# A change to a kernel

A Trainium2 kernel in raw Bass. Each change is traced through the code before it is run; then its result is given, and at the end why.

## The inputs

From the reference program:

~~~python
D_MODEL = 1024
BATCH = 1
SEQ = 256
DEPTH = 2
N_HEADS = 8
N_KV_HEADS = 2
HEAD_DIM = 64
Q_PER_KV = N_HEADS // N_KV_HEADS
ATTN_WIDTH = N_HEADS * HEAD_DIM
KV_WIDTH = N_KV_HEADS * HEAD_DIM
N_BRANCH = 3
CMP_LEN = 32
CMP_STRIDE = 16
CMP_HIDDEN = 128
SEL_LEN = 64
SEL_TOPK = 16
N_LOCAL_SEL = 2
WINDOW = 512
Q_BLOCK = 64
CONV_WIDTH = D_MODEL // 2
CONV_KERNEL = 31
MIX_WIDTH = ATTN_WIDTH + CONV_WIDTH
IN_WIDTH = ATTN_WIDTH + 6 * KV_WIDTH + N_HEADS * N_BRANCH + 2 * CONV_WIDTH
ROPE_THETA = 500000.0
ROPE_DIM = HEAD_DIM // 4
D_FF = 7 * D_MODEL // 2
N_EXPERTS = 8
TOP_K = 2
MOE_BLOCK = 128
EPS = 1e-6
MEM_LEN = 256
MLA_HEADS = 6
MLA_NOPE = 64
MLA_ROPE = 32
MLA_V = 64
MLA_Q_RANK = 256
MLA_KV_RANK = 128
ROPE_THETA_2 = 10000.0
DIFF_HEADS = 6
DIFF_HD = 32
MOBA_HEADS = 4
MOBA_HD = 64
MOBA_BLOCK = 256
MOBA_TOPK = 3
MOBA_Q_CHUNK = 32
Q_BLOCK_2 = 128
CROSS_HEADS = 4
CROSS_HD = D_MODEL // CROSS_HEADS
D_FF_2 = 4 * D_MODEL
NEG = -1e30
N_ALIBI = DIFF_HEADS + MOBA_HEADS
def setup_inputs(seed=0):
    out = dict(first_inputs(seed))
    for name, value in second_inputs(seed + 1).items():
        if name != "x":
            out[name + "_2"] = value
    return out
def setup_inputs(seed=0):
    import zlib
    import numpy as np
    out = dict(_drawn_inputs(seed))
    spreads = {}
    factors = {'q_norm_g': 4.873,
     'k_norm_g': 3.84,
     'cmp_pos_k': 6.464,
     'attn_norm_2': 4.487,
     'mla_q_norm_2': 8.0,
     'mla_kv_norm_2': 8.0,
     'diff_lambda_q1_2': 5.278,
     'diff_lambda_k1_2': 8.0,
     'diff_sub_norm_2': 7.083,
     'cross_norm_2': 8.0,
     'mem_norm_2': 8.0,
     'mlp_norm_2': 2.89,
     'final_norm_2': 2.845}
    for name, (base, spread) in spreads.items():
        noise = np.random.default_rng([zlib.crc32(name.encode()), seed]).standard_normal(out[name].shape)
        drawn = base * np.exp(spread * noise) if base else spread * noise
        out[name] = jnp.asarray(drawn.astype(out[name].dtype))
    for name, factor in factors.items():
        out[name] = (out[name] * factor).astype(out[name].dtype)
    return out
~~~

## The kernel

This version passes the check below. Parts that the changes do not touch are left out, as marked.

~~~python
from contextlib import ExitStack
import numpy as np
import concourse.bass as bass
from concourse import mybir
F32 = mybir.dt.float32
F32R = mybir.dt.float32r
I32 = mybir.dt.int32
U32 = mybir.dt.uint32
ALU = mybir.AluOpType
ACT = mybir.ActivationFunctionType
AX = mybir.AxisListType.X
P = 128
S = 256
T = S // P
# ... lines 15 to 20 left out
HEADS, KV_HEADS, HD = 8, 2, 64
QPK = HEADS // KV_HEADS
ATTN_W = HEADS * HD
CMP_LEN, CMP_STRIDE, CMP_HID = 32, 16, 128
CMP_COLS = 32
NCMP = (S - CMP_LEN) // CMP_STRIDE + 1
# ... lines 27 to 35 left out
LIN1 = 19
# ... lines 37 to 39 left out
Q0, KCMP0, VCMP0, KSLC0, VSLC0, KWIN0, VWIN0, GATE0, GLU_A0, GLU_G0 = (
# ... lines 41 to 76 left out
def build(nc, a, out):
    ctx = ExitStack()
    with ctx:
# ... lines 80 to 90 left out
        HTh = sb("HTh", [P, KC, S], F32R)
        HTl = sb("HTl", [P, KC, S], F32R)
        proj_at = nc.sbuf_base
        proj = sb("proj", [P, T, IN2])
# ... lines 95 to 105 left out
        before = sb("before", [P, P])
# ... lines 107 to 109 left out
        cvalid = sb("cvalid", [P, T])
# ... lines 111 to 139 left out
        kc_sb = sb("kc_sb", [16, 4, HD])
# ... lines 141 to 198 left out
        lin_full = sem("lin_full")
        lin_out = sem("lin_out")
# ... lines 201 to 229 left out
        conv_w_ok = sem("conv_w_ok")
# ... lines 231 to 283 left out
        def col1(layer, name, n=1, off=0):
            c = layer * C1W + C1[name] + off
            return cols[:, c:c + n]
        def col2(layer, name, n=1, off=0):
# ... lines 288 to 290 left out
        def raw_slot(r, k, n, rows=P):
# ... lines 292 to 296 left out
        def unit(t, kl, scores, bias, scale, values, dv, end, dst, kbs=None, needs=0, one=True):
# ... lines 298 to 320 left out
        def nsa_units():
            out_ = []
            for br, jt in NSA_ORDER:
                j, t = jt
                heads = [(g, 2 * j + i) for g in range(KV_HEADS) for i in range(2)]
                q = [QT[64 * g:64 * g + HD, i, tok(t)] for g, i in heads]
                if br == 0:
                    kl, kbs, needs = NCMP, [NCMP], 3
                    key = [kcT[64 * g:64 * g + HD, 0:NCMP] for g, _ in heads]
                    val = [[kc_sb[0:NCMP, 2 + g, :]] for g, _ in heads]
                    bias = ("shared", cmask[:, t, 0:NCMP])
                else:
                    kl, kbs, needs = (t + 1) * P, None, 0
                    key = [QT[64 * g:64 * g + HD, 3 + br, 0:kl] for g, _ in heads]
                    v0 = (0, VSLC0, VWIN0)[br]
                    val = [[proj[:, kb, v0 + g * HD:v0 + g * HD + HD] for kb in range(t + 1)] for g, _ in heads]
                    bias = ("shared", causal[:, S - kl:])
                sc = [[pair] for pair in zip(q, key)]
                out_.append(unit(t, kl, sc, bias, HD ** -0.5, val, HD, ("nsa", br, j), None, kbs, needs))
            return out_
# ... lines 341 to 356 left out
        def diff_units(layer):
            out_ = []
            for ha, hb in ((0, 2), (1, 3), (4, 5)):
                for t in range(T):
# ... lines 361 to 363 left out
                    for k in range(2):
                        for h in (ha, hb):
                            r, slot = (64 * (h % 2) + k * DIFF_D, h // 2) if h < 4 else (k * DIFF_D, h - 2)
                            sc.append([(QT[r:r + DIFF_D, slot, tok(t)], QT[r:r + DIFF_D, 4 + slot, 0:kl])])
                            val.append([proj[:, kb, DV0 + h * 64:DV0 + h * 64 + 64] for kb in range(t + 1)])
                            slopes.append(-SLOPES[h] / scale)
                    dst = heads_of(H[:, t, 384:768], DIFF_H)[:, ha:hb + 1:hb - ha, :]
                    out_.append(unit(t, kl, sc, ("slopes", dist[:, t, 0:kl], slopes), scale, val, 64, ("diff", layer), dst))
            return out_
        def moba_units():
            out_ = []
            for t in range(T):
# ... lines 376 to 378 left out
                for h in order:
                    r = 64 * (h % 2)
                    sc.append([(QT[r:r + 64, 8 + h // 2, tok(t)], QT[r:r + 64, 10 + h // 2, 0:kl])])
                    val.append([proj[:, kb, MV0 + h * 64:MV0 + h * 64 + 64] for kb in range(t + 1)])
# ... lines 383 to 385 left out
                out_.append(unit(t, kl, sc, bias, scale, val, 64, ("plain",), dst, needs=4))
            return out_
        def cross_units():
            out_ = []
            for g in range(2):
                for t in range(T):
                    hs = (2 * g, 2 * g + 1)
                    sc = [[(CQT8[:, 2 * h + c, tok(t)], CKT8[:, 2 * h + c, :]) for c in range(2)] for h in hs]
                    val = [[proj[:, kb, D + h * CROSS_D:D + (h + 1) * CROSS_D] for kb in range(2)] for h in hs]
                    dst = heads_of(H[:, t, 2 * g * CROSS_D:2 * (g + 1) * CROSS_D], 2)
                    out_.append(unit(t, S, sc, None, CROSS_D ** -0.5, val, CROSS_D, ("plain",), dst, needs=2 * g, one=False))
            return out_
        def heads_batch(src, base, width, n_heads, dst0, dst=None):
            out_ = []
            for h in range(0, n_heads, 2):
# ... lines 401 to 404 left out
                out_.append((srcs, target[0:width, dst0 + h:dst0 + h + k, :], None))
            return out_
        t_conv = []
        for c in range(0, CC, 2):
            t_conv.append(([proj[:, t, GLU_A0 + (c + i) * P:GLU_A0 + (c + i + 1) * P]
                            for i in range(2) for t in range(T)],
                           CT[:, c:c + 2, TAPS - 1:TAPS - 1 + S], None))
        t_cmp = []
        for v, c0 in enumerate((KCMP0, VCMP0)):
            srcs = [proj[:, t, c0 + g * HD:c0 + g * HD + HD] for g in range(2) for t in range(T)]
# ... lines 415 to 421 stand in the diff
        MIX_ORDER = (3, 2, 0, 1)
        t_mixed, t_mixed_lo = ([b[k] for k in MIX_ORDER] for b in (t_mix2, t_mix2_lo))
        t_cross_q, t_cross_k = heads_batch(CQ, 0, P, 8, 0, CQT8), heads_batch(proj, 0, P, 8, 0, CKT8)
        cross_extras = {0: t_cross_q[2:4]}
        def chunks_batch(chunks, slot, rows=P):
            return ([c for chunk in chunks for c in chunk], QT[0:rows, slot:slot + len(chunks), :], None)
        def plain_chunk(src, c0, n=P):
            return [src[:, t, c0:c0 + n] for t in range(T)]
        t_nsa = [chunks_batch([plain_chunk(proj, c0), plain_chunk(proj, c1)], slot)
                 for slot, c0, c1 in ((0, Q0, Q0 + P), (2, Q0 + 2 * P, Q0 + 3 * P), (4, KSLC0, KWIN0))]
        t_diff = []
        for c0, slot in ((DQ0, 0), (DK0, 4)):
            t_diff.append(chunks_batch([plain_chunk(proj, c0), plain_chunk(proj, c0 + P)], slot))
            t_diff.append(chunks_batch([plain_chunk(proj, c0 + 256, 64), plain_chunk(proj, c0 + 320, 64)], slot + 2, 64))
        t_moba = [chunks_batch([plain_chunk(proj, c0 + P * b) for b in range(2)], slot)
                  for c0, slot in ((MQ0, 8), (MK0, 10))]
        qn, kn = ([plain_chunk(src, P * b) for b in range(3)] for src in (proj, H))
# ... lines 439 to 443 left out
        def t_latent(layer):
            return [([proj[:, t, k * P:k * P + P] for t in range(T)], CQT[:, k:k + 1, :],
# ... lines 446 to 450 left out
        def plan():
            c = Count()
            def split(size, done=None):
# ... lines 454 to 456 left out
                raw_of.append(c.raw)
                size_of.append(size)
                pe_done.append(done)
                c.raw += 1
            def linear(widths):
                for n in widths:
                    split(HALF * n)
                    c.lin += T
                    split(HALF * n, (lin_full, c.lin))
# ... lines 466 to 474 left out
                c.hid += 2 * chunks
                c.down += chunks
            for layer in range(LAYERS):
                linear([n for _, n in IN1_BLOCKS[0:4]])
                cmp_raw.append(c.raw)
                c.raw += 2
                c.lin += 1
                linear([IN1_BLOCKS[4][1]])
                c.lin += 1 + 3
                linear([512])
                conv_raw.append(c.raw)
                c.raw += CC
                linear([512])
                if layer == 0:
                    ffn(J1, 2)
            before_moe = len(raw_of)
            c.lin += 2
            for layer in range(LAYERS):
                for k, (_, n) in enumerate(IN2_BLOCKS):
# ... lines 494 to 522 left out
        def _(sp):
# ... lines 524 to 526 left out
            def load(src, k, n, rows=P):
# ... lines 528 to 530 left out
                elif r >= RING:
                    sp.wait_ge(*users[r - RING])
                sp.dma_start(raw_slot(r, k, n, rows), src).then_inc(w_ld[r % RING], 16)
# ... lines 534 to 670 left out
        def _(pool):
# ... lines 672 to 697 left out
            for tile, v in ((mean_w, 1.0 / CONV_CH), (before, 1.0),
                            (causal, 0.0), (cmask, 0.0), (cvalid, 1.0), (mhalf, -0.5), (st, 1.0), (ang, 0.0),
                            (posf, 0.0), (kc_sb, 0.0)):
# ... lines 701 to 716 left out
            pool.affine_select(out=cvalid[:, 0:1], in_=cvalid[:, 0:1], compare_op=ALU.is_ge, fill=0.0,
# ... lines 718 to 720 left out
            pool.wait_ge(const_ok, CONST_OK)
            for layer in range(LAYERS):
                row_power(0)
                power(T * HEADS, T * 2 * KV_HEADS)
                pool.wait_ge(taps_out, 1)
                power(2)
                pool.wait_ge(lin_full, layer * LIN1 + 11)
                conv_weights(layer, CONV_ORDER)
                power(T)
                row_power(0)
            pool.memset(dispT[:].bitcast(F32), 0.0).then_inc(zeroed, 1)
            for t in range(T):
                pool.wait_ge(e_gu, t + 1)
# ... lines 734 to 745 left out
        def _(pe):
# ... lines 747 to 753 left out
            def plain(k, n, rows=P):
                pe.wait_ge(w_ld[c.raw % RING], 16 * (c.raw // RING + 1))
                c.raw += 1
                return raw_slot(c.raw - 1, k, n, rows)
# ... lines 758 to 762 left out
            def lin_bank():
                if c.lin >= 4:
                    pe.wait_ge(lin_out, c.lin - 3)
                c.lin += 1
                return 4 + (c.lin - 1) % 4
            def linear(n, late=None, mid=None, after_tile=None, halves=(0, 1), ready=None):
                banks = [lin_bank() for _ in range(T)]
                for step, half in enumerate(halves):
# ... lines 771 to 773 left out
                    for t in range(T):
                        normed(half, t)
                        for i in range(HALF):
# ... lines 777 to 779 left out
                            mm = product(PS[:, banks[t], 0:n], HTh[:, kc, tok(t)], HTl[:, kc, tok(t)], w,
                                         (slice(None), i), (step, i) == (0, 0), (step, i) == (1, HALF - 1))
                        if step == 1:
                            mm.then_inc(lin_full, 1)
# ... lines 784 to 789 left out
            def linear_by_tile(n, between):
                banks = [lin_bank() for _ in range(T)]
                w = [None, None]
                for t in range(T):
                    for half in range(2):
# ... lines 795 to 801 left out
                        if half == 1:
                            mm.then_inc(lin_full, 1)
# ... lines 804 to 807 left out
            def linear_plain(lhs, k, n_all, n):
                w = plain(k, n_all)
                for c0 in range(0, n_all, n):
                    for t in range(T):
# ... lines 812 to 815 left out
                        mm.then_inc(lin_full, 1)
            def turn(batches):
                for srcs, dst, gain in batches:
# ... lines 819 to 821 left out
                    for s in srcs:
                        rows, width = s.shape[0], s.shape[1]
# ... lines 824 to 853 left out
            def added(n):
                pe.wait_ge(lin_out, n)
# ... lines 856 to 862 left out
            def rows(n=1):
                c.misc += n
                pe.wait_ge(rows_ready, c.misc)
            def attention(units, extras={}, tail=None, amid={}):
# ... lines 867 to 869 left out
                def scores(i):
                    u, un = u0 + i, units[i]
                    if i < 2:
                        pe.wait_ge(turn_out, c.turn)
                    if un["needs"]:
                        pe.wait_ge(pt_out, extra[un["needs"] - 1] + 1)
                    if u >= 2:
                        pe.wait_ge(sm_ready, u - 1)
                    at = places(un)
                    half = len(at) // 2
                    for pair in zip(range(half), range(half, 2 * half)) if at[half] == 2 else [(m,) for m in range(len(at))]:
                        for k in range(len(un["scores"][0])):
                            for m in pair:
                                q, key = un["scores"][m][k]
                                mm = pe.matmul(PS[:, 2 * (u % 2) + at[m] // 2, (at[m] % 2) * S:(at[m] % 2) * S + un["kl"]],
                                               q, key, start=(k == 0), stop=(k == len(un["scores"][m]) - 1))
                    mm.then_inc(sc_full, 1)
                def probs(i, before_turns=None):
                    u, un = u0 + i, units[i]
                    pe.wait_ge(o_out if un["end"][0] == "nsa" else p_ready, u + 1)
                    for kb, size in enumerate(un["kbs"]):
# ... lines 891 to 893 left out
                        for m in range(len(un["scores"])):
# ... lines 895 to 897 left out
                    before_x = sum(len(extras.get(k, ())) for k in range(i))
                    if before_turns and i in before_turns:
                        before_turns[i]()
                    for x, (srcs, dst, _) in zip(extra[before_x:], extras.get(i, ())):
                        pe.wait_ge(pt_out, x - 1)
                        for k, s in enumerate(srcs):
                            rows, width = s.shape[0], s.shape[1]
                            mm = pe.transpose(PS[0:width, 4 + x % 2, k * P:k * P + rows], s, ident[0:rows, 0:rows])
                        mm.then_inc(pt_full, 1)
                def values_turned(i):
                    u, un = u0 + i, units[i]
# ... lines 909 to 922 left out
                def values(i):
                    u, un = u0 + i, units[i]
                    if un["end"][0] == "nsa":
# ... lines 926 to 929 left out
                    elif u >= 2:
# ... lines 931 to 937 left out
                    mm.then_inc(o_full, 1)
                def begin():
                    for i in range(2):
# ... lines 941 to 949 stand in the diff
                            probs(i - 1, before_turns)
                        if (i, 1) in amid:
                            amid[i, 1]()
                        if i == n and tail:
                            tail[1](u0 + tail[0])
                        if i >= 2:
                            values(i - 2)
                        if (i, 2) in amid:
                            amid[i, 2]()
                    if not tail:
                        pe.wait_ge(o_out, u0 + n)
                return begin, finish
# ... lines 962 to 1034 left out
            def moe(x0):
# ... lines 1036 to 1059 left out
                router(1, HTl, EXPERTS).then_inc(lin_full, 1)
                unread(3)
                pe.wait_ge(lin_out, c.lin)
# ... lines 1063 to 1066 left out
                mm.then_inc(lin_full, 1)
# ... lines 1068 to 1205 left out
            def first_linear(n):
                banks = [lin_bank() for _ in range(T)]
                for half in range(2):
# ... lines 1209 to 1211 left out
                    for t in range(T):
                        normed(half, t)
                        for i in range(HALF):
# ... lines 1215 to 1217 left out
                            elif t == 0:
                                pe.wait_ge(w_lo, half + 1)
                            mm = product(PS[:, banks[t], 0:n], HTh[:, kc, tok(t)], HTl[:, kc, tok(t)], w,
# ... lines 1221 to 1225 left out
                        if half == 1:
                            mm.then_inc(lin_full, 1)
# ... lines 1228 to 1238 left out
            for layer in range(LAYERS):
# ... lines 1240 to 1247 left out
                def compress(bank):
# ... lines 1249 to 1251 left out
                    for v in range(2):
                        r = cmp_raw[layer] + v
                        pe.wait_ge(w_ld[r % RING], 16 * (r // RING + 1))
                        w.append(raw_slot(r, CMP_STRIDE, CMP_HID))
# ... lines 1256 to 1260 left out
                                           w[v][:, l, :], start=(step == 0), stop=(step == steps - 1))
                    mm.then_inc(lin_full, 1)
                n = IN1_BLOCKS[4][1]
# ... lines 1264 to 1270 stand in the diff
                        mm = product(PS[:, banks[t], 0:n], HTh[:, kc, tok(t)], HTl[:, kc, tok(t)], w,
                                     (slice(None), i), kc == 0, kc == KC - 1)
                    return mm
# ... lines 1274 to 1289 left out
                def channel_mean():
                    lin_bank()
# ... lines 1292 to 1294 left out
                    mm.then_inc(lin_full, 1)
                def channel_var():
                    lin_bank()
# ... lines 1298 to 1302 left out
                    mm.then_inc(lin_full, 1)
                def channel_scale():
                    lin_bank()
                    pe.wait_ge(ln_diag, layer + 1)
                    mm = pe.matmul(ln_mean, ones[:], diag[:].rearrange("p t s -> p (t s)"), start=True, stop=True)
                    mm.then_inc(lin_full, 1)
                amid = {at: (lambda part=part: conv(*part)) for at, part in CONV_SLICES.items()}
                u0 = c.unit
                amid[9, 2] = channel_mean
                amid[11, 1] = channel_var
                amid[12, 2] = channel_scale
                begin, finish = attention(nsa_units(), nsa_extras, amid=amid)
# ... lines 1315 to 1332 stand in the diff
                    for g in range(2):
# ... lines 1334 to 1340 stand in the diff
                tiles = (1, 0) if banks[0] == 7 else (0, 1)
                for step, ks in enumerate(MIX1_ORDER):
                    for t in tiles:
                        if banks[t] == 6:
                            pe.wait_ge(lin_out, ln_done)
                        pe.wait_ge(mix_lo, 2 * layer + (2 if banks[t] == 7 else step + 1))
                        for kc in ks:
                            mm = product(PS[:, banks[t], :], HTh[:, kc, tok(t)], HTl[:, kc, tok(t)], w,
# ... lines 1349 to 1352 left out
                for t in range(T):
                    for i in range(HALF):
                        mm = product(PS[:, banks[t], :], HTh[:, HALF + i, tok(t)], HTl[:, HALF + i, tok(t)], w,
                                     (slice(None), i), False, i == HALF - 1)
                    mm.then_inc(lin_full, 1)
# ... lines 1358 to 1363 left out
            for layer in range(LAYERS):
# ... lines 1365 to 1370 left out
                rows()
# ... lines 1372 to 1376 left out
                def mixed(n):
                    rows()
# ... lines 1379 to 1388 left out
                def last_block(t, half):
# ... lines 1390 to 1399 left out
                    if half == 1:
                        mm.then_inc(lin_full, 1)
# ... lines 1402 to 1410 left out
                begin, finish = attention(diff_units(layer) + moba_units() + mla_units(), mix_extras, (8, mixed), amid)
                begin()
                linear_plain(lambda kc, t: CQT[:, 2, tok(t)], 1, 768, 384)
                finish(drained=bank_6)
# ... lines 1415 to 1425 left out
                begin, finish = attention(cross_units(), cross_extras,
# ... lines 1427 to 1435 left out
        def _(act):
# ... lines 1437 to 1474 left out
            def take(dst, func=ACT.Copy, n=None, rows=P, more=None, scale=1.0):
                c.lin += 1
                act.wait_ge(lin_full, c.lin)
                bank = 4 + (c.lin - 1) % 4
                width = n or dst.shape[-1]
                if more:
                    d2, f2, o2 = more
                    act.activation(dst, PS[0:rows, bank, 0:width], func, scale=scale)
                    return act.activation(d2, PS[0:rows, bank, o2:o2 + d2.shape[-1]], f2, scale=scale).then_inc(lin_out, 1)
                return act.activation(dst, PS[0:rows, bank, 0:width], func, scale=scale).then_inc(lin_out, 1)
# ... lines 1485 to 1495 left out
            def block_rows(layer):
                for v in range(2):
                    act.wait_ge(turned, c.turn + 1)
                    src = PS[0:HD, c.turn % 4, :].rearrange("p (g s) -> p g s", g=2)
                    for r in range(2):
                        rows = slice(64 * r, 64 * r + HD)
                        for h in range(2):
                            ins = act.activation(
                                kblk[rows, v, 8 * h:8 * h + 8, 0:2 * NCMP].rearrange("p l (g n) -> p l g n", g=2),
# ... lines 1505 to 1509 left out
                for r in range(2):
                    ins = act.activation(kblk[64 * r:64 * r + HD, :, :, 2 * NCMP:],
                                         cpos[:, layer, :, r::2].unsqueeze(3).to_broadcast([HD, 2, CMP_STRIDE, 2]), ACT.Copy)
                ins.then_inc(blk_ready, 1)
            def attention(units, extras={}, meanwhile={}, ahead_of={}):
                u0, n = c.unit, len(units)
                first, extra, c.pt = pt_order(units, extras, c.pt)
                c.unit += n
                def exps(i):
                    u, un = u0 + i, units[i]
                    act.wait_ge(sm_ready, u + 1)
                    if u >= 4:
                        act.wait_ge(o_out, u - 3)
                    for m in range(len(un["scores"])):
                        row = SM[:, u % 2, m, 0:un["kl"]]
                        ins = act.activation(row, row, ACT.Exp, bias=nb[:, u % 2, m:m + 1], scale=un["scale"],
                                             accum_out=sums[:, u % 4, m:m + 1])
                    ins.then_inc(p_ready, 1)
                def copies(i):
                    u, un = u0 + i, units[i]
                    k = len(un["scores"])
                    for kb, size in enumerate(un["kbs"]):
                        x = first[i] + kb
                        act.wait_ge(pt_full, x + 1)
                        if u >= 2:
                            act.wait_ge(o_full, u - 1)
                        act.activation(PT[0:size, u % 2, kb, 0:k, :],
                                       PS[0:size, 4 + x % 2, 0:k * P].rearrange("p (m s) -> p m s", m=k),
                                       ACT.Copy).then_inc(pt_out, 1)
                    before_x = sum(len(extras.get(k, ())) for k in range(i))
                    for x, (srcs, dst, _) in zip(extra[before_x:], extras.get(i, ())):
                        act.wait_ge(pt_full, x + 1)
# ... lines 1542 to 1547 stand in the diff
                    if i in ahead_of:
                        ahead_of[i]()
                    if i < n:
                        exps(i)
                    if i in meanwhile:
                        meanwhile[i]()
                    if i == 1:
                        copies(0)
# ... lines 1556 to 1604 left out
            def moe(gains):
                base, raw = before_moe, raw_of[before_moe - 1] + 1
                act.wait_ge(lin_out, c.lin)
# ... lines 1608 to 1692 left out
            def two_heads(t, c0):
                return proj[:, t, c0:c0 + 2 * (VSLC0 - KSLC0)].rearrange("p (a b) -> p a b", a=2)[:, :, 0:KV_HEADS * HD]
            for layer in range(LAYERS):
# ... lines 1696 to 1705 left out
                for k, (c0, n) in enumerate(IN1_BLOCKS[0:4]):
# ... lines 1707 to 1710 left out
                    elif k == 3:
                        block_rows(layer)
                    elif k == 1 and layer == 0:
# ... lines 1714 to 1719 left out
                    for t in range(T):
                        rs_t = row_rs[:, 0, t:t + 1]
                        if k == 3:
                            take(proj[:, t, c0:c0 + n], ACT.Sigmoid, scale=rs_t)
                            continue
                        c.lin += 1
                        act.wait_ge(lin_full, c.lin)
                        src = PS[:, 4 + (c.lin - 1) % 4, :]
                        if k == 0:
                            act.activation(proj[:, t, 0:ATTN_W].rearrange("p (q g d) -> p g q d", g=KV_HEADS, q=QPK),
                                           src.rearrange("p (g q d) -> p g q d", g=KV_HEADS, q=QPK),
                                           ACT.Copy, scale=rs_t).then_inc(lin_out, 1)
                        elif k == 1:
                            act.activation(proj[:, t, KCMP0:KCMP0 + 256], src[:, 0:256], ACT.Copy, scale=rs_t)
                            act.activation(two_heads(t, KSLC0), src[:, 256:512].rearrange("p (a b) -> p a b", a=2),
                                           ACT.Copy, scale=rs_t).then_inc(lin_out, 1)
                        else:
                            act.activation(two_heads(t, KWIN0), src[:, 0:256].rearrange("p (a b) -> p a b", a=2),
                                           ACT.Copy, scale=rs_t)
                            act.activation(proj[:, t, GATE0:GATE0 + 24], src[:, 256:280], ACT.Sigmoid,
                                           scale=rs_t).then_inc(lin_out, 1)
                act.activation(hid[:, 0, 0:8], ident[:, 0:8], ACT.Gelu_apprx_tanh)
                c.piece += 1
                ahead()
                take(hid_rows_sb)
# ... lines 1745 to 1751 stand in the diff
                c.turn += 1
                act.activation(rs[:, 40:48], ident[:, 0:8], ACT.Exp)
                u0 = c.unit
# ... lines 1755 to 1762 stand in the diff
                for k in range(CC):
                    act.activation(Y[:, k, :], Y[:, k, :], ACT.Silu, bias=col1(layer, "lnb", 1, k),
                                   scale=col1(layer, "lng", 1, k)).then_inc(mixT_hi, 1)
# ... lines 1766 to 1774 left out
            for layer in range(LAYERS):
# ... lines 1776 to 1779 left out
                def take_block(k):
                    c0, n = IN2_BLOCKS[k]
                    for t in range(T):
                        take(proj[:, t, c0:c0 + n], scale=row_rs[:, 0, t:t + 1])
                def take_last(t):
                    c0, n = IN2_BLOCKS[4]
                    c.lin += 1
                    act.wait_ge(lin_full, c.lin)
                    act.activation(proj[:, t, c0:c0 + n], PS[:, 6, 0:n], ACT.Copy,
                                   scale=row_rs[:, 0, t:t + 1]).then_inc(lin_out, 1)
                def take_heads(parts, width):
                    for half in range(2):
                        for t in range(T):
                            c.lin += 1
                            act.wait_ge(lin_full, c.lin)
# ... lines 1795 to 1800 left out
                            ins.then_inc(lin_out, 1)
# ... lines 1802 to 1804 left out
                for k in range(4):
# ... lines 1806 to 1812 left out
                    elif k == 2:
# ... lines 1814 to 1858 left out
        def _(dve):
# ... lines 1860 to 1862 left out
            def seq(ins):
                done[0] += 1
                ins.then_inc(dve_seq, 1)
                dve.wait_ge(dve_seq, done[0])
# ... lines 1867 to 1916 left out
            def bank_of():
                c.lin += 1
                dve.wait_ge(lin_full, c.lin)
                return 4 + (c.lin - 1) % 4
            def add_out(gains):
                c.piece += 2
                ahead()
                for n in range(2):
                    for t in range(T):
                        bank = bank_of()
                        row = X[:, t, n * 512:n * 512 + 512]
                        dve.tensor_tensor(row, PS[:, bank, :], row, ALU.add).then_inc(lin_out, 1)
# ... lines 1929 to 1931 left out
                    dve.wait_ge(lin_out, c.lin)
# ... lines 1933 to 1967 left out
            def rotate_copies(k, copies, cos, sin, signal=None):
# ... lines 1969 to 1974 left out
                for i, op in ((0, ALU.subtract), (1, ALU.add)):
                    lhs, rhs = (v.unsqueeze(1).to_broadcast([P, 4, 16]) for v in r[2 * i:2 * i + 2])
                    last = dve.tensor_tensor(copies[:, :, 16 * i:16 * i + 16], lhs, rhs, op)
                if signal is None:
# ... lines 1979 to 1985 stand in the diff
                def mask(i):
                    u, un = u0 + i, units[i]
                    n, kl = len(un["scores"]), un["kl"]
                    dve.wait_ge(sc_full, u + 1)
                    if i >= 2:
                        dve.wait_ge(pt_full, first[i - 2] + len(units[i - 2]["kbs"]))
# ... lines 1992 to 1995 left out
                    elif un["bias"][0] == "shared":
# ... lines 1997 to 2009 left out
                def weigh(i):
                    u, un = u0 + i, units[i]
                    _, br, j = un["end"]
                    gates = proj[:, un["t"], GATE0:GATE0 + 24].rearrange("p (g q b) -> p g q b", g=KV_HEADS, b=3)[
                        :, :, 2 * j:2 * j + 2, br]
                    n, kl = len(un["scores"]), un["kl"]
                    cf = coef[:, u % 2, 0:n]
                    cf2 = cf.rearrange("p (a b) -> p a b", a=2)
# ... lines 2018 to 2025 stand in the diff
                    u, un = u0 + i, units[i]
                    n, dv, t, dst, kind = len(un["scores"]), un["dv"], un["t"], un["dst"], un["end"]
                    dve.wait_ge(o_full, u + 1)
                    cf = coef[:, u % 2, 0:n]
                    seq(dve.reciprocal(cf, sums[:, u % 4, 0:n]))
                    o = heads_of(PS[:, o_bank(un, u), 0:n * dv], n)
                    tmp = otmp[:].rearrange("p (m d) -> p m d", m=4)
                    if kind[0] == "plain":
                        by = bc4(cf, dv)
                        if len(dst.shape) == 4:
                            o = o.rearrange("p (a b) d -> p a b d", a=2)
                            by = cf.rearrange("p (a b) -> p a b", a=2).unsqueeze(3).to_broadcast(list(dst.shape))
                        dve.tensor_tensor(dst, o, by, ALU.mult).then_inc(o_out, 1)
                    elif kind[0] == "diff":
                        seq(dve.tensor_tensor(cf, cf, lam4[:, kind[1], :], ALU.mult))
                        seq(dve.tensor_tensor(tmp, o, bc4(cf, dv), ALU.mult))
                        dve.tensor_tensor(dst, tmp[:, 0:2, :], tmp[:, 2:4, :], ALU.add).then_inc(o_out, 1)
# ... lines 2043 to 2048 stand in the diff
                    if between is not None:
                        between(i, count + 2)
                    if not turned_values and i >= 2:
                        end(i - 2)
# ... lines 2053 to 2058 left out
            def add_out_squared(gains):
                c.piece += 4
                ahead()
                for n in range(2):
                    for t in range(T):
                        bank = bank_of()
                        row = X[:, t, n * 512:n * 512 + 512]
                        dve.tensor_tensor(row, PS[:, bank, :], row, ALU.add).then_inc(lin_out, 1)
# ... lines 2067 to 2070 left out
                    dve.wait_ge(lin_out, c.lin)
# ... lines 2072 to 2127 left out
            def moe(layer):
# ... lines 2129 to 2141 left out
                ins.then_inc(lin_out, 1)
                dve.wait_ge(lin_out, c.lin)
# ... lines 2144 to 2354 left out
            for layer in range(LAYERS):
# ... lines 2356 to 2386 left out
                def head_squares(h0, n):
                    view = proj[:, :, h0 * HD:(h0 + n) * HD]
# ... lines 2389 to 2409 left out
                dve.wait_ge(lin_out, base + 2)
                head_squares(0, HEADS)
# ... lines 2412 to 2419 left out
                head_scale(0, HEADS)
                seq(head_gain(0, HEADS, 0))
                seq(head_turn(0, HEADS))
                dve.wait_ge(lin_out, base + 6)
                head_squares(HEADS, 2 * KV_HEADS)
# ... lines 2425 to 2427 left out
                head_scale(HEADS, 2 * KV_HEADS)
                head_gain(HEADS, KV_HEADS, 2)
                seq(head_gain(HEADS + KV_HEADS, KV_HEADS, 3))
                head_turn(HEADS, 2 * KV_HEADS).then_inc(rows_ready, 1)
                c.piece += 1
                ahead()
                if layer == 1:
                    distances()
                c.piece += 2
# ... lines 2437 to 2442 stand in the diff
                                             scalar=row_rs[:, 0, t:t + 1], in1=proj[:, t, GLU_G0:GLU_G0 + 512],
                                             op0=ALU.mult, op1=ALU.mult).then_inc(lin_out, 1)
                dve.wait_ge(rs_out, c.rs)
                glu(0)
# ... lines 2447 to 2451 left out
                def between(i, n):
                    if i in CONV_OUT:
                        ch = CONV_ORDER[CONV_OUT[i]]
# ... lines 2455 to 2469 stand in the diff
                        rotate(kk[:, :, 0:8], kk[:, :, 8:16], cos[0:NCMP, :], sin[0:NCMP, :], 2, 8, rows_ready)
                    elif i == 8:
                        mix_low(0)
                    elif i == 9 and layer == 1:
# ... lines 2474 to 2476 left out
                    elif i == 10:
                        bank_of()
                        dve.tensor_tensor(Y, Y, ln_mean.unsqueeze(1).to_broadcast([P, CC, S]), ALU.subtract).then_inc(lin_out, 1)
                        dve.wait_ge(lin_out, c.lin)
                        dve.tensor_tensor(SQ, Y, Y, ALU.mult).then_inc(ln_sq, 1)
                    elif i == 11:
                        bank_of()
                        dve.tensor_scalar(st[:, 0:T], ln_var, EPS, None, ALU.add).then_inc(pow_in, 1)
                    elif i == 12:
                        power()
                        for t in range(T):
                            dve.tensor_scalar(diag[:, t, :], ident[:], rs[:, t:t + 1], None, ALU.mult).then_inc(
                                (lin_out, ln_diag)[t], 1)
                    elif i == 13:
                        bank_of()
# ... lines 2492 to 2498 stand in the diff
                    dve.wait_ge(mixT_hi, layer * CC + k + 1)
                    seq(dve.tensor_copy(HTh[:, CC + k, :], Y[:, k, :]))
                    ins = dve.tensor_tensor(HTl[:, CC + k, :], Y[:, k, :], HTh[:, CC + k, :].bitcast(F32), ALU.subtract)
# ... lines 2502 to 2508 left out
            for layer in range(LAYERS):
# ... lines 2510 to 2524 left out
                dve.wait_ge(lin_out, base + 2)
                parts = [(t, c0, n, 2 * t + i) for t in range(T) for i, (c0, n) in enumerate(((0, QRANK), (CKV0, KVR)))]
                junk = SM[:].rearrange("p a b c -> p (a b c)")
                for t, c0, n, o in parts:
                    view = proj[:, t, c0:c0 + n]
# ... lines 2530 to 2532 left out
                for t, c0, n, o in parts:
                    view = proj[:, t, c0:c0 + n]
# ... lines 2535 to 2538 left out
                dve.wait_ge(lin_out, base + 10)
                for t in range(T):
                    sin, cos = sin_cos(24 + 16 * t, 16)
                    rotate_apart(QR[:, t, :, :], cos, sin)
                    rotate_copies(proj[:, t, KR0:KR0 + MROPE], KR4[:, t, :, :], cos, sin,
# ... lines 2544 to 2546 left out
                def between(i, n):
# ... lines 2548 to 2610 left out
def kernel(**inputs):
# ... lines 2612 to 2625 left out
    rows = []
# ... lines 2627 to 2646 left out
~~~

## The check

Each version is built for the chip and then run in the instruction-level simulator with its race detector on. The run must end, and the outputs must be finite and agree with the reference within bounds. A version can fail by a data race, a semaphore race, a deadlock, NaN or inf, wrong values, a read of memory that it has not written, or a refusal by the build. The simulator fills memory that was never written with NaN and refuses most reads of bytes that still belong to an earlier tile.

## Change 1, to the kernel above

~~~diff
--- before.py
+++ after.py
@@ -415,7 +415,7 @@
             t_cmp.append((srcs, QT[0:HD, 6 + 2 * v:8 + 2 * v, :], None))
         ln_mean, ln_var = PS[:, 6, 0:S], PS[:, 6, 0:T]
         t_kc = ([kc_sb[0:NCMP, 0:2, :].rearrange("p g d -> p (g d)")], kcT[:, 0:NCMP].unsqueeze(1), None)
-        nsa_extras = {0: t_conv, 2: [t_kc]}
+        nsa_extras = {0: t_conv, 1: [t_kc]}
         MIX1_ORDER = ((0, 2), (1, 3))
         nsa_out = PS[:, 7, :].rearrange("p (g s) -> p g s", g=KV_HEADS)
         t_mix2, t_mix2_lo = (heads_batch(H, 0, P, 8, 0, dst) for dst in (HTh, HTl))
@@ -941,9 +941,10 @@
                         scores(i)
                 def finish(before_turns=None, drained=None):
                     pe.wait_ge(lin_out, drained or c.lin)
+                    ahead_ = 1 if units[0]["end"][0] == "nsa" else 0
                     for i in range(1, n + 2):
-                        if 2 <= i < n:
-                            scores(i)
+                        if 2 <= i + ahead_ < n:
+                            scores(i + ahead_)
                         if (i, 0) in amid:
                             amid[i, 0]()
                         if i <= n:
@@ -1264,7 +1265,8 @@
                 c.raw += 2 + CC
                 cmp_bank = lin_bank()
                 cmp_lin = c.lin
-                banks = [lin_bank() for _ in range(T)]
+                banks = [lin_bank()]
+                kc_bank = lin_bank()
                 def half_products(half, t, w):
                     for i in range(HALF):
                         kc = half * HALF + i
@@ -1315,18 +1317,17 @@
                 w = split_slot(piece(), HALF, n)
                 half_products(0, 0, w)
                 compress(cmp_bank)
+                banks.append(lin_bank())
                 half_products(0, 1, w).then_inc(w_half, 1)
                 rows()
                 turn(t_nsa)
                 w = split_slot(piece(), HALF, n)
-                kc_bank = lin_bank()
                 added(cmp_lin)
                 pe.matmul(PS[:, kc_bank, 256:316], hid_rows_sb, with_pos[:].rearrange("p v n -> p (v n)"), start=True,
                           stop=True).then_inc(turned, 1)
                 c.turn += 1
                 half_products(1, 0, w).then_inc(lin_full, 1)
                 begin()
-                half_products(1, 1, w).then_inc(lin_full, 1)
                 if layer == 0:
                     pe.wait_ge(const_ld, 16 * 5)
                 for v in range(2):
@@ -1334,7 +1335,8 @@
                         mm = pe.matmul(PS[0:NCMP, kc_bank, (2 * v + g) * HD:(2 * v + g + 1) * HD],
                                        hid[:, v, g * NCMP:(g + 1) * NCMP], cw2[:, layer, v, :], start=True, stop=True)
                 mm.then_inc(lin_full, 1)
-                finish({2: rows})
+                half_products(1, 1, w).then_inc(lin_full, 1)
+                finish({1: rows})
                 ln_done = c.lin
                 banks = [lin_bank() for _ in range(T)]
                 w = split_slot(piece(), HALF, 512)
@@ -1542,6 +1544,15 @@
                         cols_ = sum(s.shape[0] for s in srcs)
                         act.activation(dst, PS[0:dst.shape[0], 4 + x % 2, 0:cols_].rearrange(
                             "p (m s) -> p m s", m=dst.shape[1]), ACT.Copy).then_inc(pt_out, 1)
+                if units[0]["end"][0] == "nsa":
+                    for i in range(n + 1):
+                        if i < n:
+                            exps(i)
+                        if i >= 1:
+                            copies(i - 1)
+                        if i in meanwhile:
+                            meanwhile[i]()
+                    return
                 for i in range(n + 1):
                     if i >= 2:
                         copies(i - 1)
@@ -1745,7 +1756,7 @@
                 c.piece += 1
                 ahead()
                 turn(t_nsa)
-                c.lin += 2
+                c.lin += 1
                 act.wait_ge(turned, c.turn + 1)
                 act.activation(hid[:].rearrange("p v n -> p (v n)"), PS[:, 4 + c.lin % 4, 256:316],
                                ACT.Gelu_apprx_tanh).then_inc(turn_out, 1)
@@ -1755,8 +1766,9 @@
                 def mix_of(j):
                     act.wait_ge(o_full, u0 + 6 * (j + 1))
                     act.activation(HTh[:, j:CC:2, :], nsa_out, ACT.Copy).then_inc(mix_hi, 1)
-                attention(nsa_units(), nsa_extras, {7: lambda: mix_of(0)},
-                          {1: lambda: take(kc_sb[0:NCMP, :, :].rearrange("p a b -> p (a b)"), rows=NCMP)})
+                take(kc_sb[0:NCMP, :, :].rearrange("p a b -> p (a b)"), rows=NCMP)
+                c.lin += 1
+                attention(nsa_units(), nsa_extras, {7: lambda: mix_of(0)})
                 c.lin += 3
                 mix_of(1)
                 act.wait_ge(lin_out, c.lin)
@@ -1979,7 +1991,7 @@
                     seq(last)
                 else:
                     last.then_inc(signal, 1)
-            def attention(units, extras={}, between=None):
+            def attention(units, extras={}, between=None, early={}):
                 u0, count = c.unit, len(units)
                 first, _, c.pt = pt_order(units, extras, c.pt)
                 c.unit += count
@@ -2018,8 +2030,6 @@
                     dve.wait_ge(p_ready, u + 1)
                     seq(dve.reciprocal(cf, sums[:, u % 4, 0:n]))
                     seq(dve.tensor_tensor(cf2, cf2, gates, ALU.mult))
-                    if br == 0:
-                        seq(dve.tensor_scalar(cf, cf, cvalid[:, un["t"]:un["t"] + 1], None, ALU.mult))
                     tile = SM[:, u % 2, 0:n, 0:kl]
                     dve.tensor_tensor(tile, tile, bc4(cf, kl), ALU.mult).then_inc(o_out, 1)
                 def end(i):
@@ -2043,6 +2053,8 @@
                 for i in range(count + 2):
                     if i < count:
                         mask(i)
+                    if i in early:
+                        early[i]()
                     turned_values = units[0]["end"][0] == "nsa"
                     if turned_values and 1 <= i <= count:
                         weigh(i - 1)
@@ -2437,6 +2449,9 @@
                 ahead()
                 kk = kc_sb[0:NCMP, 0:2, :]
                 c.lin = base + 9
+                for t in range(T):
+                    shares = proj[:, t, GATE0:GATE0 + 3 * HEADS].rearrange("p (h b) -> p h b", b=3)[:, :, 0]
+                    dve.tensor_scalar(shares, shares, cvalid[:, t:t + 1], None, ALU.mult)
                 def glu(t):
                     bank = bank_of()
                     dve.scalar_tensor_tensor(out=proj[:, t, GLU_A0:GLU_A0 + 512], in0=PS[:, bank, :],
@@ -2455,15 +2470,13 @@
                         dve.wait_ge(conv_full, layer * CC + CONV_OUT[i] + 1)
                         dve.tensor_scalar(Y[:, ch, :], PS[:, 6, 0:S], col1(layer, "cb", 1, ch), None,
                                           ALU.add).then_inc(conv_out, 1)
-                    if i == 1:
-                        glu(1)
-                        c.lin += 1
-                        dve.wait_ge(lin_out, base + 12)
+                    if i == 0:
+                        dve.wait_ge(lin_out, base + 11)
                         sq = norm_tmp[0:NCMP, 0:2 * HD].rearrange("p (h d) -> p h d", d=HD)
                         seq(dve.tensor_tensor(sq, kk, kk, ALU.mult))
                         seq(dve.tensor_reduce(st[0:NCMP, 0:2], sq, AX, ALU.add))
                         eps_in(2, HD)
-                    elif i == 2:
+                    elif i == 1:
                         power()
                         heads_norm(kk, 0, 2, HD, bc[0:NCMP, layer * B1W + HD:layer * B1W + 2 * HD], 0)
                         sin, cos = sin_cos(16, 8)
@@ -2492,7 +2505,10 @@
                         scale = ln_mean.unsqueeze(1).to_broadcast([P, CC, S])
                         dve.tensor_tensor(Y, Y, scale, ALU.mult).then_inc(lin_out, 1)
                 c.turn += 2 + 3 + 1
-                attention(nsa_units(), nsa_extras, between)
+                def second_glu():
+                    c.lin += 1
+                    glu(1)
+                attention(nsa_units(), nsa_extras, between, {1: second_glu})
                 mix_low(1)
                 ahead()
                 for k in range(CC):
~~~

### Trace

1. The diff, hunk by hunk:
 - `nsa_extras`: `t_kc` moves from unit 2 to unit 1 (kc_sb, kcT).
 - `finish`: NSA scores are issued one unit earlier (PSUM banks 0-3).
 - `banks`/`kc_bank`: the linear-bank order becomes cmp, tile 0, kc, tile 1.
 - PE body: `half_products(1, 1, w)` moves behind the kc matmuls, so their `lin_full` increments swap; `finish({1: rows})`.
 - ACT `attention`: NSA loop of exps, copies, meanwhile.
 - ACT caller: `c.lin += 1`, kc take before attention, `c.lin += 1`.
 - DVE `attention`: `early`. `weigh` loses the cvalid multiply.
 - DVE caller: cvalid folded into the gates; kc normalisation moves to i = 0 and 1; second glu at `early[1]`.

2. Linear numbering, with base = 19·layer. Four blocks use base+1..8. PE now assigns cmp = 9, tile 0 = 10, kc = 11, tile 1 = 12. Increments follow that order: compress, `half_products(1, 0, w)`, kc, `half_products(1, 1, w)`. ACT takes 9, skips to 10, reads bank `4 + c.lin % 4` (number 11's bank), takes kc as 11, then reaches 12; `c.lin += 3` gives 15 as before. DVE's `glu(0)` is 10 and `second_glu` skips 11 and takes 12. All three engines agree.

3. Banks. Layer 0: cmp 4, tile 0 5, kc 6, tile 1 7. Layer 1: 7, 4, 5, 6. Does `lin_bank` still protect them? The kc call waits for `lin_out` base+7, and the late tile 1 call for base+8. Both come from the ACT sigmoid takes that follow `block_rows`, and neither needs later PE work. The accumulation left open in tile 1 does not share a bank with kc. `finish` waits for `lin_out` base+12 before the transposes and the convolution use banks 4 to 6.

4. Can `finish` and DVE block each other? base+12 needs `early[1]`, which needs `mask(1)` (scores of `begin`) and `between(0)`, which waits for base+11. That is the ACT take of kc, fed by PE before `finish`. No cycle. At that wait 10 and 11 are the only possible increments, since 12 is later on DVE, so 11 cannot be met early.

5. Score lead. Iteration 1: `scores(2)` needs `sm_ready` 1, from `mask(0)`. Middle, iteration 6: `scores(7)` needs `mask(5)`, already past before `weigh(5)`. Last: the condition `i + ahead_ < n` stops at unit n-1. For kcT, `t_kc` is issued in `probs(1)`, iteration 2; a first compressed unit k is scored in iteration k-1. Formerly `probs(2)` in iteration 3 preceded `scores(k)` in iteration k. Both demand k ≥ 4, so the two shifts cancel. `rows` waits before it for `rows_ready` from `between(1)`, which does not depend on `probs(1)`.

6. ACT order. `exps(i)` before `copies(i-1)` needs `mask(i)`, hence `pt_full` for the blocks of unit i-2. Their PSUM slots need copies up to unit i-3, plus at most one own copy from `copies(i-2)`, done at ACT iteration i-1. `copies(i-1)` waits for `values(i-3)`, PE iteration i-1. `mix_of(0)` at 7 needs `values(5)`, after `copies(5)`. No cycle.

7. Gate folding. `shares` is [P, 8] in SBUF, branch index 0, with a [P, 1] scalar: legal for the Vector engine. The gates are written by the ACT takes of numbers 5 and 6 and DVE has passed `lin_out` base+6. `weigh` reads `gates` behind several `seq` waits. The factor is applied once per tile, and other branches are untouched.

8. Who else counts `lin_full` at base+11? Pool: `pool.wait_ge(lin_full, layer * LIN1 + 11)` followed by `conv_weights(layer, CONV_ORDER)`. In the old order 11 was the increment of `half_products(1, 1, w)`, the last read of the fifth block's second weight half. Now 11 is the kc matmul, and that half is read afterwards. The line was not changed.

9. The plan has the same constant. `linear([IN1_BLOCKS[4][1]])` runs after `c.lin += 1`: from 9, `c.lin += T` gives 11 and `split(HALF * n, (lin_full, c.lin))` records base+11 as that half's PE release. It too is now met while `half_products(1, 1, w)` is still to run.

10. Does the early release touch the same bytes? Raw numbers per layer: four blocks 0-7, cmp 8-9, fifth block 10-11, mix half 12-13, conv `conv_raw` 14-17 (`c.raw += CC`). The convolution therefore owns raw ring slots. RING is in a left-out line; a value of 6 would place conv 17 over raw 11, exactly the half released at 11. The body of `conv_weights` and `split_slot` are left out too, so the overlap is an inference, supported by both constants naming 11.

11. Is there another order that saves it? Before the wait Pool does `power(2)`, fed by `between(0)`, which waits for `lin_out` base+11 only, that is kc. Nothing there depends on number 12. The Trainium skill's overview calls the engines independent processors that need a semaphore between them. While PE runs HALF steps of `product` into tile 1's bank, Pool may already write the diagonals. A consumer of the plan entry on DVE or ACT after attention would be ordered by `glu(1)`; Pool is not.

12. Weighing. Numbering, banks, the score lead, the ACT loop and the gates close. The stale base+11 release leaves Pool's weight writes unordered with the moved second-half matmuls, on every schedule if the memory is shared. The forecast is a data race on the weight slot; the doubt is the unseen slot layout.

Verdict before the run: it fails with a data race (chance of passing: 36 in 100).

### Result

The version failed with a data race.

~~~text
RaceCondition: Single-core race (core 0)
WRITE(conv_w_49) without proper synchronization with prior op READ(HTh) which is PE instruction #360, but this WRITE is only synchronized with PE instructions through #358.
Prior Instruction I-1577 :  PE Matmult out=[dt.float32@PS_set+3584:[[4096, 128], [1, 512]]] in=[dt.float32r@Wl_set:[[6144, 128], [1, 512]], dt.float32r@HTh_set+1152:[[2048, 128], [1, 128]]] start_tensor_calc=False stop_tensor_calc=False tile_size=(128, 128) tile_position=(0, 0) 
Current Instruction I-1108 :  PL TensorTensor out=[dt.float32@conv_w_49_set+1024:[[4096, 128], [1, 1024]]] in=[dt.float32@rt8_set+32:[[256, 128], [1, 32], [0, 32]], dt.float32@row_mask_set:[[32, 128], [0, 32], [1, 32]]] op=AluOpType.mult  update:S[conv_w_ok]++1
~~~

## Trying a fix

Steps 8 to 11 found it: Pool's TensorTensor into `conv_w_49` is ordered only through PE #358, while matmul #360 still reads `Wl`. Number base+11 is now kc. Pool's wait and the plan's release of the fifth block's second half must both name base+12.

~~~diff
--- before.py
+++ after.py
@@ -479,7 +479,7 @@
                 cmp_raw.append(c.raw)
                 c.raw += 2
-                c.lin += 1
+                c.lin += 2
                 linear([IN1_BLOCKS[4][1]])
-                c.lin += 1 + 3
+                c.lin += 3
                 linear([512])
                 conv_raw.append(c.raw)
@@ -725,5 +725,5 @@
                 pool.wait_ge(taps_out, 1)
                 power(2)
-                pool.wait_ge(lin_full, layer * LIN1 + 11)
+                pool.wait_ge(lin_full, layer * LIN1 + 12)
                 conv_weights(layer, CONV_ORDER)
                 power(T)
~~~

Number 12 comes from the last matmul that reads the fifth block's second half, so Pool's writes and any planned refill follow it. The plan still reaches 15 before the mix block and 19 per layer. PE needs nothing from either waiter before issuing 12, so a deadlock is unlikely. The remaining risk is a second fault hidden by this race, such as missing order around the folded gates or in left-out lines. Chance of passing: 82 in 100.

The patched version passed the check.

The run confirms the base+12 wait as a cure: Pool's writes now follow number 12. It does not test the plan edit alone, and the patched version was not run on a chip. The try says that steps 8 to 11 "found it"; they found the stale count, but not the bytes, for the conflicting read is `READ(HTh)`. That nothing Pool or the plan holds back is needed before 12 rests partly on left-out lines. Pool gives up writing beside the late half; the change keeps its parts.

## Why change 1 failed

The bytes in conflict are activations, not weights: the prior read is of chunk 4 of tile 1 in `HTh` (1152 = 4·256 + 128), so `conv_w_49` shares memory with `HTh`. The declaration that overlays them is not printed, so the overlap is known from the message.

Before the change, 11 was the increment of `half_products(1, 1, w)`, the fifth block's last matmul. One wait therefore covered its reads of `HTh` as well as of the weight half. The values for the preceding `power(2)` then came from `between(1)`, which ran `glu(1)` first, and that call waits for number 11 too. After the change they come from `between(0)`, which waits only for `lin_out` base+11, now the take of kc, so neither wait orders Pool after the late half.

The rule, from the message: a write must be ordered after every earlier read of its bytes. The increment numbered 12 sits on the block's last matmul, and the Trainium skill's tensor engine page has matmuls complete in program order.

A chip could be harmed: the overview page calls engines independent and unsynchronised access a real hazard. Not run.

The trace in hindsight. The forecast of a data race was right, and step 8 decided it with the stale `layer * LIN1 + 11`; step 11 rightly found that `power(2)` does not cover it. The shared bytes were wrong. Step 12's "data race on the weight slot" is false: the reported conflict is over `HTh`. Step 10's raw 11 against conv 17 rested on a guessed RING of 6 and on left-out bodies, and is not the reported pair.

Step 9's second stale count, the plan entry at base+11, is real in the printed arithmetic (9+2); the patched version records base+12. No run shows it failing alone. The bank recount of step 3 holds: 4, 5, 6, 7, then 7, 4, 5, 6.

To carry over. When a change reorders work that increments a counted semaphore, recompute every absolute count waited for on other engines and in any plan of releases. For each, list everything the old count implied was finished, reads of activations as well as of weights.
